# A change to a kernel

A Trainium2 kernel in raw Bass. Each change is traced through the code before it is run; then its result is given, and at the end why.

## The inputs

From the reference program:

~~~python
D_MODEL = 1024
BATCH = 1
SEQ = 256
DEPTH = 1
HEAD_DIM = 64
MOBA_HEADS = 8
NSA_HEADS = 8
NSA_KV_HEADS = 2
NSA_GROUP = NSA_HEADS // NSA_KV_HEADS
MIX_WIDTH = (MOBA_HEADS + NSA_HEADS) * HEAD_DIM
MOBA_BLOCK = 256
MOBA_TOPK = 3
NSA_CMP_LEN = 32
NSA_CMP_STRIDE = 16
NSA_SLC_BLOCK = 64
NSA_SLC_TOPN = 16
NSA_WINDOW = 512
NSA_BRANCHES = 3
N_EXPERTS = 32
TOP_K = 4
D_FF = D_MODEL
SWIGLU_LIMIT = 7.0
SWIGLU_ALPHA = 1.702
MOE_ROW_BLOCK = 256
Q_BLOCK = 64
RMS_EPS = 1e-5
NEG_BIG = -1e30
NSA_GATE_COLS = NSA_BRANCHES * NSA_HEADS
IN_COLS = 3 * MOBA_HEADS * HEAD_DIM + NSA_HEADS * HEAD_DIM + 2 * NSA_BRANCHES * NSA_KV_HEADS * HEAD_DIM + NSA_GATE_COLS
kernel_name = 'hybrid_moba_nsa_moe_alibi'
_drawn_inputs = setup_inputs
def setup_inputs(seed: int = 0) -> dict:
    key = jax.random.key(seed)
    k = jax.random.split(key, 20)
    hd, L = HEAD_DIM, NSA_CMP_LEN
    def nrm(kk, shape, scale):
        return jax.random.normal(kk, shape, jnp.float32) * scale
    return {
        'x': nrm(k[0], (BATCH, SEQ, D_MODEL), 1.0),
        'attn_norm_g': 1.0 + nrm(k[1], (DEPTH, D_MODEL), 0.02),
        'w_in': nrm(k[2], (DEPTH, D_MODEL, IN_COLS), D_MODEL ** -0.5),
        'cmp_pe_k': nrm(k[3], (DEPTH, L, hd), 0.1),
        'cmp_pe_v': nrm(k[4], (DEPTH, L, hd), 0.1),
        'cmp_w1_k': nrm(k[5], (DEPTH, L * hd, hd), (L * hd) ** -0.5),
        'cmp_w2_k': nrm(k[6], (DEPTH, hd, hd), hd ** -0.5),
        'cmp_w1_v': nrm(k[7], (DEPTH, L * hd, hd), (L * hd) ** -0.5),
        'cmp_w2_v': nrm(k[8], (DEPTH, hd, hd), hd ** -0.5),
        'w_out': nrm(k[9], (DEPTH, MIX_WIDTH, D_MODEL), MIX_WIDTH ** -0.5),
        'ffn_norm_g': 1.0 + nrm(k[10], (DEPTH, D_MODEL), 0.02),
        'w_router': nrm(k[11], (DEPTH, D_MODEL, N_EXPERTS), D_MODEL ** -0.5),
        'b_router': nrm(k[12], (DEPTH, N_EXPERTS), 0.01),
        'w_up': nrm(k[13], (DEPTH, N_EXPERTS, D_MODEL, 2 * D_FF), D_MODEL ** -0.5),
        'b_up': nrm(k[14], (DEPTH, N_EXPERTS, 2 * D_FF), 0.01),
        'w_down': nrm(k[15], (DEPTH, N_EXPERTS, D_FF, D_MODEL), D_FF ** -0.5),
        'b_down': nrm(k[16], (DEPTH, N_EXPERTS, D_MODEL), 0.01),
        'final_norm_g': 1.0 + nrm(k[17], (D_MODEL,), 0.02),
    }
def setup_inputs(seed=0):
    import zlib
    import numpy as np
    out = dict(_drawn_inputs(seed))
    spreads = {}
    factors = {'cmp_pe_k': 3.153, 'b_up': 8.0, 'b_down': 8.0, 'final_norm_g': 2.872}
    for name, (base, spread) in spreads.items():
        noise = np.random.default_rng([zlib.crc32(name.encode()), seed]).standard_normal(out[name].shape)
        drawn = base * np.exp(spread * noise) if base else spread * noise
        out[name] = __import__('jax').numpy.asarray(drawn.astype(out[name].dtype))
    for name, factor in factors.items():
        out[name] = (out[name] * factor).astype(out[name].dtype)
    return out
~~~

## The kernel

This version passes the check below. Parts that the changes do not touch are left out, as marked.

~~~python
from contextlib import ExitStack
import concourse.bass as bass
from concourse import mybir
P = 128
ALU = mybir.AluOpType
ACT = mybir.ActivationFunctionType
AX = mybir.AxisListType
F32 = mybir.dt.float32
I32 = mybir.dt.int32
U32 = mybir.dt.uint32
ds = bass.ds
TOK = 64
# ... lines 13 to 17 left out
def hybrid_layer(nc, x, attn_norm_g, w_in, cmp_pe_k, cmp_pe_v, cmp_w1_k, cmp_w2_k, cmp_w1_v, cmp_w2_v, w_out,
                 ffn_norm_g, w_router, b_router, w_up, b_up, w_down, b_down, final_norm_g, out):
    _, S, D = x.shape
    E = w_router.shape[2]
    F = w_down.shape[2]
    HD = 64
# ... lines 24 to 49 left out
    UP_UNITS = 4
    DOWN_UNITS = 2
    EXPERT_UNITS = UP_UNITS + DOWN_UNITS
# ... lines 53 to 63 left out
    job_at = {n: i for i, n in enumerate(jobs)}
    last_job_of_chunk = {"vn": "vn1", "nq": "nq1", "kk": "kcvc", "mv": "mv1", "mq": "mq1", "mk": "mk3"}
    ctx = ExitStack()
    with ctx:
        def sb(name, shape, dt=F32):
            return ctx.enter_context(nc.sbuf_tensor(name, shape, dt))
        def sem(name):
            return ctx.enter_context(nc.semaphore(name))
        ps = ctx.enter_context(nc.psum_tensor("ps", [P, 8, 512], F32))
# ... lines 73 to 91 left out
        xt = sb("xt", [P, NT, D])
# ... lines 93 to 98 left out
        sq_sum = sb("sq_sum", [P, 6, 4])
        ms = sb("ms", [P, 6])
        root = sb("root", [P, 6])
        rstd = sb("rstd", [P, 6])
        eps = sb("eps", [P, 1])
# ... lines 104 to 107 left out
        at = [0]
        BUP_AT = 2680
        def carve(n, *dims):
            a = work[:, at[0]:at[0] + n]
            at[0] += n
            assert at[0] <= WORK
# ... lines 114 to 136 left out
        at[0] = BUP_AT
        R = [carve(2 * LP * 15, 2, LP, 15) for _ in range(2)]
        hx = carve(64)
        assert at[0] <= BUP_AT + 1024
# ... lines 141 to 148 left out
        attention_end = at[0]
        at[0] = 0
# ... lines 151 to 153 left out
        yv = carve(512)
# ... lines 155 to 160 left out
        WT = work[2 * E:3 * E, at[0] - 144:at[0] + 112]
        top = carve(16, 2, 8)
        top4 = carve(16, 2, 8)
        splits = [None, work[:, at[0]:at[0] + P]]
# ... lines 165 to 171 left out
        assert at[0] == BUP_AT
        bup = carve(1024)
        bd = bup[2 * E:3 * E]
        sel = carve(64)
        eye2 = carve(32)
        pcol = carve(2)
        pm = carve(128, 2, 64)
# ... lines 179 to 184 stand in the diff
        more_k = carve(MORE)
        flag = carve(MORE)
        nflag = carve(1)
        rank = carve(MORE)
        iota_o = carve(NOV)
        split0 = work[:, at[0]:at[0] + P]
# ... lines 191 to 197 left out
        at[0] = max(at[0], attention_end)
        pw = carve(256, 2, 128)
        wr = pw.rearrange("p n t -> p (n t)").rearrange("p (k e) -> p k e", e=E)
        cT = carve(256, 2, 128)
        br = cT[:, 0, 0:E]
        prmT = cT[:, 1, 0:48]
# ... lines 204 to 211 left out
        XG, XTB = 0, 1
# ... lines 213 to 217 left out
        OUT = [[4, 5], [6, 7]]
# ... lines 219 to 224 left out
        last_half_in = {u: sem(f"last_half_in{u}") for u in (3, 5)}
# ... lines 226 to 244 left out
        squared = [sem(f"squared{h}") for h in range(2)]
        rooted = sem("rooted")
        dve_chain = sem("dve_chain")
        ms_ready = sem("ms_ready")
        rstd_ready = sem("rstd_ready")
# ... lines 250 to 315 left out
        a_ready = sem("a_ready")
        aT_done = sem("aT_done")
        aT_read = sem("aT_read")
        down_used = sem("down_used")
        y_read = sem("y_read")
        cT_done = sem("cT_done")
# ... lines 322 to 327 stand in the diff
        x_v = x.rearrange("o (n p) d -> (o n) p d", p=P)
        out_v = out.rearrange("o (n p) d -> (o n) p d", p=P)
        win_v = w_in.rearrange("o (k p) n -> p (o k) n", p=P)
        up_v = w_up.rearrange("o e (u p j) f -> (o e) u p (j f)", p=P, j=4)
        down_v = w_down.rearrange("o e (p j) d -> (o e) p (j d)", p=P)
        def win_unit(c, k):
# ... lines 334 to 361 left out
        def single(g):
            return extra[:, :] if g in EXTRAS else ring[:, slot_of(g), :]
        def same_place(g):
            return [f for f in range(EXPERT_UNITS * E)
# ... lines 366 to 368 left out
        def loaded_by(g):
            return once_in[UNITS] if g in EXTRAS else place_in[slot_of(g)]
        def arrivals(last):
            return sum(2 if UNITS <= g < HALF_END else 1 for g in same_place(last)
                       if UNITS <= g <= last and not EXPERT_UNITS * PAIRED <= g < EXPERT_UNITS * LATE)
        def single_in(g):
            if g < UNITS:
                return once_in[g], 32 if g in (0, 6, 8, UNITS - 1) else 16
            return loaded_by(g), 16 * arrivals(g)
        def pair_at(c, i):
            return (slot_of(EXPERT_UNITS * LOOPED) // 2 + 3 * c + i) % PAIRS
# ... lines 380 to 385 left out
        def _(sp):
            for n in range(NT):
                sp.dma_start(xt[:, n, :], x_v[n]).then_inc(x_in[n], 16)
            def load_win(c, half, lo, n, at):
                k = slice(4 * half, 4 * half + 4)
                place = ring[:, spot(CHUNKS.index(c)), 0:KD * chunk_width[c]].rearrange("p (k n) -> p k n", k=KD)
                sp.dma_start(place[:, k, at:at + n], win_v[:, k, lo:lo + n]).then_inc(win_in[c][half], 16)
            nq = ring[:, spot(CHUNKS.index("nq")), :].rearrange("p (k n) -> p k n", k=KD)
            for q in range(4):
                k = slice(2 * q, 2 * q + 2)
# ... lines 396 to 409 left out
            def load_unit(e, u, place, loaded):
                part = slice(u % 2 * UNIT, u % 2 * UNIT + UNIT)
                if u < UP_UNITS:
                    sp.dma_start(place, up_v[ds(e, 1), u // 2].rearrange("a p f -> p (a f)")[:, part])\
                      .then_inc(loaded, 16)
                else:
                    sp.dma_start(place, down_v[ds(e, 1)].rearrange("a p f -> p (a f)")[:, part])\
                      .then_inc(loaded, 16)
            def half_of(place, half):
                return place[:, half * UNIT // 2:(half + 1) * UNIT // 2]
            def load_half(e, u, half, at, loaded):
                part = slice(u % 2 * UNIT + half * UNIT // 2, u % 2 * UNIT + (half + 1) * UNIT // 2)
                rows = up_v[ds(e, 1), u // 2] if u < UP_UNITS else down_v[ds(e, 1)]
                sp.dma_start(at, rows.rearrange("a p f -> p (a f)")[:, part]).then_inc(loaded, 16)
            def load_pair(e, i, place, loaded):
                if i < 2:
                    sp.dma_start(place, up_v[ds(e, 1), i].rearrange("a p f -> p (a f)")).then_inc(loaded, 16)
                else:
                    sp.dma_start(place, down_v[ds(e, 1)].rearrange("a p f -> p (a f)")).then_inc(loaded, 16)
# ... lines 429 to 436 left out
            for u, c in enumerate(CHUNKS):
                if c == "mv":
                    load_half(1, 2, 0, half_of(single(8), 0), once_in[8])
# ... lines 440 to 444 left out
                if u == 0:
                    load_half(0, 0, 0, half_of(single(0), 0), once_in[0])
                    load_half(1, 5, 1, half_of(single(UNITS + 1), 1), place_in[spot(0)])
                else:
                    load_unit(0, u, single(u), once_in[u])
            def used(g):
                b, u = g // EXPERT_UNITS, g % EXPERT_UNITS
                if u < UP_UNITS:
                    sp.wait_ge(up_used, b * UP_UNITS + u + (b > 0))
                else:
                    sp.wait_ge(down_used, b * DOWN_UNITS + u - UP_UNITS + 1)
            sp.wait_ge(job_done, job_at["om10"] + 1)
            load_half(1, 0, 0, half_of(single(6), 0), once_in[6])
            sp.wait_ge(job_done, job_at["om11"] + 1)
            load_half(1, 0, 1, half_of(single(6), 1), once_in[6])
            sp.wait_ge(pv_done, NSLOT)
            load_unit(1, 1, single(7), once_in[7])
            load_half(1, 2, 1, half_of(single(8), 1), once_in[8])
            load_half(0, 0, 1, aside, once_in[0])
            sp.wait_ge(half_done, 3)
            load_half(1, 3, 0, half_of(single(9), 0), once_in[9])
            sp.wait_ge(half_done, 5)
            load_half(1, 3, 1, half_of(single(9), 1), once_in[9])
# ... lines 468 to 471 left out
            load_half(1, 5, 0, half_of(single(UNITS + 1), 0), place_in[spot(0)])
            sp.wait_ge(first_half_used, 2)
            load_half(2, 0, 0, half_of(single(UNITS + 2), 0), place_in[spot(1)])
            used(1)
            load_half(2, 0, 1, half_of(single(UNITS + 2), 1), place_in[spot(1)])
            def half_used(g):
                b, u = g // EXPERT_UNITS, g % EXPERT_UNITS
                if u < UP_UNITS:
                    sp.wait_ge(first_half_used, b * UP_UNITS + u + 1)
                else:
                    sp.wait_ge(first_down_used, b * DOWN_UNITS + u - UP_UNITS + 1)
            for g in range(UNITS + 3, HALF_END):
                half_used(user_of_place(g))
                load_half(g // EXPERT_UNITS, g % EXPERT_UNITS, 0, half_of(single(g), 0), loaded_by(g))
                used(user_of_place(g))
                load_half(g // EXPERT_UNITS, g % EXPERT_UNITS, 1, half_of(single(g), 1), loaded_by(g))
            for g in range(HALF_END, PAIRED * EXPERT_UNITS):
                used(user_of_place(g))
                load_unit(g // EXPERT_UNITS, g % EXPERT_UNITS, single(g), loaded_by(g))
            def load_pairs(b, c):
                for i in range(3):
                    if i == 0:
                        sp.wait_ge(up_used, b * UP_UNITS + (4 - 2 * UP_UNITS))
                    elif i == 1:
                        sp.wait_ge(down_used, b * DOWN_UNITS + (2 - 2 * DOWN_UNITS))
                    else:
                        sp.wait_ge(up_used, b * UP_UNITS + (2 - UP_UNITS))
                    load_pair(b, i, pair_place(pair_at(c, i)), pair_in[pair_at(c, i)])
            for b in range(PAIRED, LOOPED):
                for i in range(3):
                    used(user_of_place(EXPERT_UNITS * b + 2 * i + 1))
                    load_pair(b, i, pair_place(pair_at(b - LOOPED, i)), pair_in[pair_at(b - LOOPED, i)])
            with sp.Fori(0, (LATE - LOOPED) // CYCLE) as m:
                for r in range(CYCLE):
                    load_pairs(m * CYCLE + (LOOPED + r), r)
            for b in range(LATE - (LATE - LOOPED) % CYCLE, LATE):
                load_pairs(b, (b - LOOPED) % CYCLE)
# ... lines 509 to 515 stand in the diff
                    load_unit(b, u, single(g), loaded_by(g))
            used(EXTRAS[-1])
            sp.dma_start(gfin, final_norm_g.rearrange("(o d) -> o d", o=1).partition_broadcast(P)
                         .rearrange("p o d -> p (o d)")).then_inc(gfin_in, 16)
            sp.wait_ge(ovi_ready, 1)
            more = sp.value_load(ovi[0:1, 2 * NOV:2 * NOV + 1], min_val=0, max_val=NOV)
            with sp.If(more > 0):
                with sp.Fori(0, more) as o:
                    e = sp.value_load(ovi[0:1, ds(o, 1)], min_val=0, max_val=E - 1)
                    sp.wait_ge(down_used, o * DOWN_UNITS + E * DOWN_UNITS)
                    for u in range(EXPERT_UNITS):
                        load_unit(e, u, ring[:, spot(6 + u), :], place_in[spot(6 + u)])
            for half in range(2):
                h = slice(512 * half, 512 * half + 512)
# ... lines 530 to 535 left out
        def _(pool):
# ... lines 537 to 542 left out
            pool.memset(eps[:], EPS).then_inc(ident_ready, 1)
# ... lines 544 to 593 left out
        def _(act):
# ... lines 595 to 600 left out
            act.activation(root[:, 5:6], ident[:, 0:1], ACT.Sqrt)
            def square(n):
                act.wait_ge(x_in[n], 16)
                act.activation(xs[:, n, :], xt[:, n, :], ACT.Square, accum_out=sq_sum[:, n, 0:1]).then_inc(squared[0], 1)
            def take_root(j):
                act.wait_ge(ms_ready, j - 1)
                act.activation(root[:, j:j + 1], ms[:, j:j + 1], ACT.Sqrt, scale=1.0 / D, bias=eps[:]).then_inc(rooted, 1)
# ... lines 608 to 610 left out
            for k in range(4, 8):
                t = act.activation(xT[:, k, 0:P], ps[:, XB[1], (k - 4) * P:(k - 3) * P], ACT.Copy, scale=gaT[:, k:k + 1])
            t.then_inc(xT_ready[1], 1)
            square(1)
            act.wait_ge(squared[0], 2)
            act.activation(root[:, 0:2], sq_sum[:, 0:2, 0], ACT.Sqrt, scale=1.0 / D, bias=eps[:]).then_inc(rooted, 2)
            def read_job(name):
# ... lines 618 to 622 left out
                if kind in ("mq", "nq"):
                    t = act.activation((mqT if kind == "mq" else nqT)[:, 2 * n:2 * n + 2, :], pair, ACT.Copy,
                                       scale=-HD ** -0.5)
                elif name == "mk0":
                    t = act.activation(mkT[:, 0:2, :], pair, ACT.Copy)
                elif kind == "mk":
                    t = act.activation(mkT[:, n, :], b[:, 0:S], ACT.Copy)
                elif kind == "mv":
                    t = act.activation(mv[:, n, :], b, ACT.Copy)
                elif kind == "ks":
                    t = act.activation(kT, pair, ACT.Copy)
                elif kind == "vn":
                    act.activation(vn[:, n, :], b[:, 0:256], ACT.Copy)
                    t = act.activation(gtmp[:, n, :], b[:, 256:280], ACT.Exp, scale=-1.0)
                elif kind == "cm":
                    act.wait_ge(const_ready, 7)
                    for g in range(G):
                        k = slice(g * HD, (g + 1) * HD)
                        act.activation(kcT[k, 16 * g:16 * g + NC], b[k, 0:NC], ACT.Copy)
                    for g in range(G):
                        for r in range(2):
                            k = slice(64 * g + 32 * r, 64 * g + 32 * r + 32)
                            t = act.activation(vc[k, r, g * HD:(g + 1) * HD], b[k, HD + g * HD:HD + (g + 1) * HD],
                                               ACT.Copy)
                elif kind == "ct":
                    t = act.activation(pcT, pair, ACT.Copy)
# ... lines 649 to 653 left out
            def exp_z(s, m):
                q = (s % 2) * 2 + m
                act.wait_ge(z_done, 2 * s + m + 1)
                act.activation(z[:, q, 0:P], z[:, q, 0:P], ACT.Exp, bias=zmin[:, q, 0:1], scale=-1.0,
                               accum_out=zsum[:, q, 0:1])
                act.activation(z[:, q, P:3 * P], z[:, q, P:3 * P], ACT.Exp, bias=zmin[:, q, 1:2], scale=-1.0,
                               accum_out=zsum[:, q, 1:2]).then_inc(exp_done, 1)
            def read_pT(s, m):
# ... lines 662 to 664 left out
                act.activation(pT[:, m, :], ps[:, TB[m], 0:3 * P], ACT.Copy).then_inc(pT_read, 1)
            for s in range(NSLOT + 1):
                if s == NSA_SLOTS + 1:
                    act.wait_ge(cpv_done, 1)
                    act.activation(oT[:, 2:4, :], ps[:, OB[1], :].rearrange("p (k q) -> p k q", k=2), ACT.Copy)\
# ... lines 670 to 675 left out
                if s == NSLOT - 1:
                    act.wait_ge(pv_done, NSLOT - 2)
                    act.activation(oT[:, 4:6, :], ps[:, OB[0], :].rearrange("p (k q) -> p k q", k=2), ACT.Copy)\
                       .then_inc(moba01_read, 1)
                for name in jobs_of_slot.get(s, []):
# ... lines 681 to 686 left out
                    if name == "cm1":
                        act.wait_ge(gelu_t, 1)
                        act.activation(hsq[:, 0:30], ht[:, 0:30], ACT.Exp, scale=-2.0 * 0.7978845608028654)\
                           .then_inc(gelu_exp, 1)
                    if name == "cs":
                        act.wait_ge(cz_ready, 1)
                        act.activation(cz_h[:, :, :, 0:NC], cz_h[:, :, :, 0:NC], ACT.Exp, scale=-1.0)\
                           .then_inc(cexp_done, 1)
            act.wait_ge(pv_done, NSLOT)
            act.activation(oT[:, 7, :], ps[:, SB[1], 0:S], ACT.Copy).then_inc(moba3_read, 1)
            act.activation(root[:, 5:6], ident[:, 0:1], ACT.Sqrt)
            for a in range(4):
                act.activation(eye2[a * E:a * E + E, :], ident[a * E:a * E + E, a * E:a * E + E], ACT.Copy)\
                   .then_inc(eye2_ready, 1)
            act.wait_ge(eye2_ready, 4)
            act.activation(sel[0:2 * E], eye2[0:2 * E, 0:1].broadcast_to([2 * E, TOK]), ACT.Copy).then_inc(sel_ready, 1)
            def square_part(j, part, n, lo, hi):
                if j == 3:
                    act.wait_ge(squared[0], 3 + part)
                act.activation(dump[part][:, 0:hi - lo], xt[:, n, lo:hi], ACT.Square, accum_out=sq_sum[:, j, part:part + 1])\
                   .then_inc(squared[0], 1)
            def read_x2T(n, k0, k1, bank, turned):
                act.wait_ge(xT_ps, turned)
                act.activation(x2T[:, k0:k1, n * P:(n + 1) * P],
                               ps[:, bank, 0:(k1 - k0) * P].rearrange("p (k q) -> p k q", q=P), ACT.Copy)\
# ... lines 712 to 718 left out
            take_root(2)
# ... lines 720 to 727 left out
            act.activation(splits[1], ps[:, COLUMNS[1], P:2 * P], ACT.Copy).then_inc(columns_read[1], 1)
            take_root(3)
            act.wait_ge(td_ready, 1)
            act.activation(texp, tdiff, ACT.Exp).then_inc(te_ready, 1)
            def read_xg(b):
                act.wait_ge(xg_done, b + 1)
                act.activation(xg.rearrange("q (j p) -> q j p", j=4),
                               ps[:, XG, :].rearrange("q (p j) -> q j p", j=4), ACT.Copy)\
                   .then_inc(xg_read, 1)
# ... lines 737 to 743 stand in the diff
                act.activation(cT, ps[:, XG, 0:256].rearrange("p (n q) -> p n q", n=2), ACT.Copy).then_inc(cT_read, 1)
                act.wait_ge(aT_done, b + 1)
# ... lines 746 to 753 stand in the diff
                   .then_inc(sel_ready, 1)
            act.wait_ge(xg_done, 1)
            for i in range(2):
                act.activation(xg.rearrange("q (j p) -> q j p", j=4)[:, i::2],
                               ps[:, XG, :].rearrange("q (p j) -> q j p", j=4)[:, i::2], ACT.Copy)\
                   .then_inc((first_copied, xg_read)[i], 1)
            act.activation(root[:, 5:6], ident[:, 0:1], ACT.Silu)
# ... lines 761 to 763 left out
            read_rest(0, False)
            def run(i):
# ... lines 766 to 768 left out
                read_rest(i, True)
            with act.Fori(1, TAIL) as i:
                run(i)
            act.wait_ge(wT_done, 1)
            act.activation(WT, ps[2 * E:3 * E, XTB, 128:384], ACT.Copy).then_inc(wT_read, 1)
            with act.Fori(TAIL, E - 1) as i:
                run(i)
            act.wait_ge(last_swi, 1)
            act.activation(t2[:, :, 0:64], t1[:, :, 0:64], ACT.Silu, scale=ALPHA).then_inc(last_sig, 1)
# ... lines 778 to 784 stand in the diff
                with act.Fori(0, more) as o:
                    e = act.value_load(ovi[0:1, ds(o, 1)], min_val=0, max_val=E - 1)
                    select(o + E, e)
                    read_xg(o + E)
                    silu(o + E)
                    read_rest(o + E, True)
# ... lines 791 to 809 stand in the diff
                act.wait_ge(scaled_by_g, half + 1)
                act.activation(xs[:, 0, h], xs[:, 0, h], ACT.Copy, scale=rstd[:, 4:5]).then_inc(fin_act, 1)
        @block.tensor
        def _(pe):
            def warm(n):
                for _ in range(n):
# ... lines 816 to 819 left out
            def transposes(src, n, ks, bank):
                for i, k in enumerate(ks):
# ... lines 822 to 851 left out
            def job(name):
# ... lines 853 to 859 left out
                elif kind in ("mq", "mk"):
# ... lines 861 to 863 left out
                elif kind == "mv":
                    t = along(b, "mv", int(name[2]), 0, 512)
                elif name == "nq0":
                    for k in range(KD):
# ... lines 868 to 874 left out
                        for a in range(2):
                            for g in range(G):
                                t = pe.matmul(b[g * HD:(g + 1) * HD, a * S:(a + 1) * S],
                                              win_unit("nq", k)[:, g * S + a * HD:g * S + (a + 1) * HD], xT[:, k, :],
                                              start=(k == 0 and a == 0), stop=(k == KD - 1), skip_group_check=True)
                elif name == "nq1":
                    for a in range(2):
                        o = (2 + a) * HD
                        for k in range(KD):
                            x_k = normed(k)
                            for g in range(G):
                                t = pe.matmul(b[g * HD:(g + 1) * HD, a * S:(a + 1) * S],
                                              win_unit("nq", k)[:, g * S + o:g * S + o + HD], x_k,
                                              start=(k == 0), stop=(k == KD - 1), skip_group_check=True)
                elif kind == "kc":
                    for a in range(2):
                        t = across(b[:, a * S:(a + 1) * S], "kk", lambda w: w[:, a * P:(a + 1) * P])
                elif kind == "ks":
                    for a in range(2):
                        t = across(b[:, a * S:(a + 1) * S], "kk", lambda w: w[:, (2 + a) * P:(3 + a) * P])
                elif kind == "vn":
                    t = along(b[:, 0:280], "vn", int(name[2]), 0, 280)
                elif name == "cm1":
                    pe.wait_ge(cmpw_in, 64)
                    pe.wait_ge(r_ready, 4)
                    for c in range(LP):
                        for i, w in enumerate((w1k, w1v)):
                            t = pe.matmul(b[i * HD:(i + 1) * HD, 0:30], w[:, c, :], R[i][:, :, c, :],
                                          start=(c == 0), stop=(c == LP - 1), skip_group_check=True)
                elif name == "cm2":
# ... lines 905 to 911 left out
                elif kind == "cs":
# ... lines 913 to 917 left out
                elif kind == "ct":
# ... lines 919 to 923 left out
                elif kind == "om":
# ... lines 925 to 961 left out
            def values(s):
# ... lines 963 to 966 left out
                first = slots[s] in (("slc", 0), ("slc", 2), ("moba", 0), ("moba", 2), ("moba", 3))
                for m in range(2):
                    pe.matmul(out_of(s, m), head_of(s, m)[2](0), pT[:, m, 0:S], start=first, stop=True,
                              skip_group_check=True)
                for m in range(2):
                    t = pe.matmul(out_of(s, m)[:, P:S], head_of(s, m)[2](1), pT[:, m, S:S + P], start=False, stop=True,
                                  skip_group_check=True)
                t.then_inc(pv_done, 1)
            def compressed_values():
                wait_job_read(pe, "ct")
                for j in range(HG):
                    t = pe.matmul(ps[:, OB[j // 2], (j % 2) * S:(j % 2) * S + S], vc[:, j % 2, :], pcT[:, j // 2, :],
                                  start=False, stop=True, skip_group_check=True)
# ... lines 980 to 998 left out
            def columns(n, ks, ready, end):
                pe.wait_ge(x2T_ready, ready)
                for k in ks:
                    g = k % 4 * E
                    t = pe.matmul(ps[g:g + E, COLUMNS[n], P:2 * P], wr[:, k, :], x2T[:, k, n * P:(n + 1) * P],
                                  start=(k < 4), stop=(k + 4 >= end), skip_group_check=True)
                return t
            def route(n, ks, ready):
                pe.wait_ge(x2T_ready, ready)
                for k in ks:
                    pe.matmul(ps[:, LOGITS[n], 0:E], x2T[:, k, n * P:(n + 1) * P], wr[:, k, :],
                              start=(k == ks[0]), stop=False, skip_group_check=True)
            def fold(n, start):
                pe.wait_ge(columns_read[n], 1)
                pe.wait_ge(eye2_ready, 4)
                pe.matmul(ps[:, LOGITS[n], 0:E], splits[n], eye2[:, :], start=start, stop=True, skip_group_check=True)\
                  .then_inc(logits_done, 1)
            def keep_warm(n):
                for _ in range(n):
                    pe.matmul(ps[:, OUT[0][0], 0:P], ident[:, :], ones[:], start=True, stop=True)
            def gather_tile(n):
                for h in range(2):
                    t = pe.matmul(ps[h * 64:(h + 1) * 64, XG, :], pm[:, n, :], xt[:, n, h * 512:(h + 1) * 512],
                                  start=(n == 0), stop=(n == 1), skip_group_check=True)
                return t
            def gather(b, first=False):
                pe.wait_ge(pm_ready, b + 1)
                if not first:
                    pe.wait_ge(y_read, b - 1)
# ... lines 1028 to 1030 left out
            def gather_turn(b):
                pe.wait_ge(xg_read, b + 1)
                for j in range(4):
                    t = pe.transpose(ps[:, XTB, j * P:(j + 1) * P], xg[:, j * P:(j + 1) * P], ident[:, :])
                t.then_inc(xgT_done, 1)
            def up_bias(b, prev):
                pe.wait_ge(sel_ready, b + 1)
                if prev:
                    pe.wait_ge(aT_read, b * 2)
                for a in range(2):
                    for h in range(2):
                        t = pe.matmul(UP[h * 64:h * 64 + 64, a, :], sel[a * E:a * E + E],
                                      bup[a * E:a * E + E, :].rearrange("e (p h x) -> e p h x", h=2, x=8)[:, :, h, :],
                                      start=True, stop=False, skip_group_check=True)
                t.then_inc(bias_used, 1)
            def up_first(unit):
                for i, k in enumerate((0, 2, 3, 4, 5, 6, 7, 1)):
                    if i < 3:
                        pe.wait_ge(first_xgT, i + 1)
                    elif k == 5:
                        pe.wait_ge(xgT_read, 1)
                    row = aside if k == 1 else unit(k // 2)[:, k % 2 * 2 * F:(k % 2 + 1) * 2 * F]
                    row = row.rearrange("k (p h x) -> k p h x", h=2, x=8)
                    for a in range(2):
                        for h in range(2):
                            t = pe.matmul(UP[h * 64:h * 64 + 64, a, :], xgT[:, k, :], row[:, a * 64:(a + 1) * 64, h, :],
                                          start=False, stop=(k == 1), skip_group_check=True)
                    t.then_inc(first_half_used if k % 2 == 0 else up_used, 1)
            def up(b, prev, unit, last=False, halves=False):
                up_bias(b, prev)
                pe.wait_ge(xgT_read, b + 1)
                for u in range(UP_UNITS):
                    w = unit(u)
                    for j in range(2):
                        k = 2 * u + j
                        if last and k == KD - 1:
                            pe.wait_ge(last_half_in[u], 16)
                        row = w[:, j * 2 * F:(j + 1) * 2 * F].rearrange("k (p h x) -> k p h x", h=2, x=8)
                        for a in range(2):
                            for h in range(2):
                                t = pe.matmul(UP[h * 64:h * 64 + 64, a, :], xgT[:, k, :],
                                              row[:, a * 64:(a + 1) * 64, h, :],
                                              start=False, stop=(k == KD - 1), skip_group_check=True)
                            if last and k == KD - 1 and a == 0:
                                t.then_inc(half_up, 1)
                        if halves and j == 0:
                            t.then_inc(first_half_used, 1)
                    t.then_inc(up_used, 1)
            def combine_turn(b, ahead):
                pe.wait_ge(pw_ready, b + 1)
                pe.wait_ge(xg_read, b + 1 + ahead)
                for n in range(NT):
                    t = pe.transpose(ps[:, XG, n * P:(n + 1) * P], pw[:, n, :], ident[:, :])
                t.then_inc(cT_done, 1)
            def act_turn(b):
                pe.wait_ge(a_ready, b + 1)
                for j in range(4):
# ... lines 1088 to 1101 stand in the diff
                                          w[:, j * D + h * 512:j * D + (h + 1) * 512],
                                          start=(u == 0 and j == 0), stop=(u == DOWN_UNITS - 1 and j == 3),
                                          skip_group_check=True)
# ... lines 1105 to 1119 stand in the diff
                    pe.wait_ge(pair_in[i], pair_loaded(m, c, u // 2))
                    return ring[:, 2 * i + u % 2, :]
                return unit
            def in_singles(b):
                def unit(u):
                    pe.wait_ge(*single_in(EXPERT_UNITS * b + u))
                    return single(EXPERT_UNITS * b + u)
                return unit
            def run(b, unit, table_read=None, halves=False):
                up(b, True, unit, halves=halves)
                gather(b + 1)
                combine(b - 1)
# ... lines 1132 to 1136 left out
                down(b, unit, halves=halves)
            table = ps[:, XTB, :]
# ... lines 1139 to 1160 left out
            def down_bias():
                pe.wait_ge(late_in, 16)
                for n in range(NT):
                    for h in range(2):
                        pe.matmul(ps[:, OUT[n][h], :], WT[:, n * P:(n + 1) * P], bd[:, h * 512:(h + 1) * 512],
                                  start=False, stop=True, skip_group_check=True)
            def residual():
                for n in range(NT):
                    for h in range(2):
                        pe.matmul(ps[:, OUT[n][h], :], ident[:, :], xt[:, n, h * 512:(h + 1) * 512],
                                  start=False, stop=True, skip_group_check=True)
# ... lines 1172 to 1179 left out
            columns(0, range(0, 4), 1, 8)
            columns(0, range(4, 8), 2, 8).then_inc(columns_done, 1)
# ... lines 1182 to 1185 left out
            columns(1, range(0, 4), 3, 6)
# ... lines 1187 to 1191 left out
            columns(1, range(4, 6), 4, 6).then_inc(columns_done, 1)
# ... lines 1193 to 1204 left out
            for i, j in enumerate((0, 2, 3, 1)):
# ... lines 1206 to 1210 left out
            gather(1, first=True)
# ... lines 1212 to 1214 left out
            down(0, in_singles(0), halves=True)
            up(1, True, in_singles(1), halves=True)
            gather(2)
            combine(0, first=True)
# ... lines 1219 to 1221 left out
            down(1, in_singles(1), halves=True)
            for b in range(2, LOOPED):
                run(b, in_singles(b) if b < PAIRED else in_pairs(0, b - LOOPED), halves=b < HALVED)
# ... lines 1225 to 1230 left out
                    down_bias()
                if b == TAIL + 3:
                    residual()
                run(b, in_pairs((b - LOOPED) // CYCLE, (b - LOOPED) % CYCLE) if b < LATE else in_singles(b), table_read)
            last = in_singles(E - 1)
            up(E - 1, True, last, last=True)
# ... lines 1237 to 1244 stand in the diff
                    def over(u):
                        late = max(f for f in range(EXPERT_UNITS * E) if f not in EXTRAS and slot_of(f) == spot(6 + u))
                        pe.wait_ge(place_in[spot(6 + u)], o * 16 + (16 + 16 * arrivals(late)))
                        return ring[:, spot(6 + u), :]
                    gather(o + E)
                    gather_turn(o + E)
# ... lines 1251 to 1253 left out
                    down(o + E, over)
                    combine(o + E)
        @block.vector
        def _(dve):
# ... lines 1258 to 1262 left out
            def mean(j, parts, k=2):
                for h, count in parts:
                    dve.wait_ge(squared[h], count)
                dve.tensor_reduce(ms[:, j:j + 1], sq_sum[:, j, 0:k], AX.X, ALU.add).then_inc(ms_ready, 1)
            def invert(j):
                dve.wait_ge(rooted, j + 1)
                dve.reciprocal(rstd[:, j:j + 1], root[:, j:j + 1]).then_inc(rstd_ready, 1)
                dve.wait_ge(rstd_ready, j + 1)
            def add(n, half, bank):
                h = slice(512 * half, 512 * half + 512)
                return dve.tensor_tensor(xt[:, n, h], ps[:, bank, :], xt[:, n, h], ALU.add)
# ... lines 1274 to 1282 left out
            for k in range(7):
                w = 1 << k
                link(dve.tensor_scalar(cols[:, w:2 * w], cols[:, 0:w], float(w), None, ALU.add))
            link(dve.transpose(lane, cols[:, 0:32]))
            for q in range(1, 4):
                part = lane[32 * q:32 * q + 32, 0:1]
                link(dve.tensor_scalar(part, part, 32.0 * q, None, ALU.add))
# ... lines 1290 to 1295 left out
            dve.wait_ge(rooted, 2)
            dve.reciprocal(rstd[:, 0:2], root[:, 0:2]).then_inc(rstd_ready, 2)
            dve.wait_ge(rstd_ready, 2)
            dve.tensor_tensor(rdiag, ident[:].unsqueeze(1).broadcast_to([P, NT, P]),
                              rstd[:, 0:2].unsqueeze(2).broadcast_to([P, NT, P]), ALU.mult).then_inc(rdiag_ready, 1)
# ... lines 1301 to 1314 left out
            def gelu_tail():
                dve.wait_ge(gelu_exp, 1)
                link(dve.tensor_scalar(hsq[:, 0:30], hsq[:, 0:30], 1.0, None, ALU.add))
                link(dve.reciprocal(hsq[:, 0:30], hsq[:, 0:30]))
                k = slice(0, HD)
                dve.tensor_tensor(hTk[k, 0:30], hsq[k, 0:30], hx[k, 0:30], ALU.mult).then_inc(gelu_done, 1)
                dve.wait_ge(const_ready, 7)
                k = slice(HD, 2 * HD)
# ... lines 1323 to 1328 left out
            def compressed_softmax():
# ... lines 1330 to 1332 left out
                link(dve.tensor_reduce(csum, cv, AX.X, ALU.add))
                link(dve.tensor_scalar(csum, csum, 1e-30, None, ALU.max))
                link(dve.reciprocal(crec, csum))
# ... lines 1336 to 1342 left out
            def shift(s, m):
# ... lines 1344 to 1350 left out
                dve.tensor_tensor_reduce(z[:, q, 0:P], b[:, 0:P], tabs[:, i, P:2 * P], 1.0, 3e38,
                                         ALU.add, ALU.min, zmin[:, q, 0:1])
                dve.tensor_tensor_reduce(z[:, q, P:3 * P], b[:, P:3 * P], tabs[:, i, :], 1.0, 3e38,
                                         ALU.add, ALU.min, zmin[:, q, 1:2]).then_inc(z_done, 1)
# ... lines 1355 to 1368 left out
            for s in range(NSLOT + 1):
# ... lines 1370 to 1392 left out
                for name in jobs_of_slot.get(s, []):
# ... lines 1394 to 1431 left out
                    if name[:2] == "om":
                        dve.wait_ge(job_done, j + 1)
                        add(int(name[2]), int(name[3]), PJ[j % 2]).then_inc(read, 1)
# ... lines 1435 to 1471 left out
            dve.tensor_tensor_reduce(dump[1][:, 256:512], xt[:, 1, 768:1024], xt[:, 1, 768:1024], 1.0, 0.0,
                                     ALU.mult, ALU.add, sq_sum[:, 3, 2:3]).then_inc(squared[1], 1)
# ... lines 1474 to 1497 left out
            def swiglu(b):
                dve.wait_ge(up_used, b * UP_UNITS + UP_UNITS)
# ... lines 1500 to 1503 left out
                dve.scalar_tensor_tensor(out=av, in0=t3, scalar=1.0, in1=t2, op0=ALU.add, op1=ALU.mult)\
                   .then_inc(a_ready, 1)
            def swiglu_last(b):
                lo, hi = slice(0, 64), slice(64, P)
# ... lines 1508 to 1511 left out
                dve.wait_ge(up_used, b * UP_UNITS + UP_UNITS)
# ... lines 1513 to 1516 left out
                dve.scalar_tensor_tensor(out=av[:, :, lo], in0=t3[:, :, lo], scalar=1.0, in1=t2[:, :, lo],
                                         op0=ALU.add, op1=ALU.mult).then_inc(last_swi, 1)
# ... lines 1519 to 1521 left out
                dve.scalar_tensor_tensor(out=av[:, :, hi], in0=t3[:, :, hi], scalar=1.0, in1=t2[:, :, hi],
                                         op0=ALU.add, op1=ALU.mult).then_inc(a_ready, 1)
            def read_aT(b):
                dve.wait_ge(aT_done, b + 1)
                dve.tensor_scalar(aT[:, 2:4, :], UP[:, 1, 0:256].rearrange("p (a q) -> p a q", a=2), 1.0 / ALPHA, None,
                                  ALU.mult)\
                   .then_inc(aT_read, 1)
            for i, j in enumerate((0, 2, 3, 1)):
                dve.wait_ge(*((first_turned, i + 1) if i < 3 else (xgT_done, 1)))
                dve.tensor_tensor(xgT.rearrange("p (h j) t -> p j h t", h=2)[:, j],
# ... lines 1532 to 1536 left out
            link(dve.tensor_reduce(tsum, texp, AX.X, ALU.add))
            link(dve.reciprocal(trec, tsum))
# ... lines 1539 to 1563 left out
            def over_counts():
                dve.wait_ge(table_done, 1)
                link(dve.tensor_copy(cnt[0:E], ps[0:E, XTB, 64:65]))
                link(dve.tensor_tensor(flag[0:E], cnt[0:E].broadcast_to([E, MORE]), more_k[0:E], ALU.is_gt))
                dve.tensor_reduce(nflag[0:E], flag[0:E], AX.X, ALU.add).then_inc(nflag_ready, 1)
            def over_ranks():
                dve.wait_ge(table_done, 2)
                link(dve.tensor_copy(cnt[0:E], ps[0:E, XTB, 0:1]))
                link(dve.tensor_scalar(rank[0:E], more_k[0:E], 1.0 / CAP, -1.0, ALU.mult, ALU.add))
                link(dve.tensor_scalar(rank[0:E], rank[0:E], cnt[0:E], None, ALU.add))
# ... lines 1574 to 1577 left out
                link(dve.tensor_reduce(Rk[0:E], Rsel[0:E].rearrange("p k i -> p i k"), AX.X, ALU.add))
# ... lines 1579 to 1581 left out
                dve.tensor_reduce(Rb[0:E], Rsel[0:E].rearrange("p k i -> p i k"), AX.X, ALU.add)\
                   .then_inc(rsel_ready, 2)
            def over_list():
                dve.wait_ge(table_done, 3)
                link(dve.tensor_copy(ovt, ps[:, XTB, 64:65 + 2 * NOV]))
# ... lines 1587 to 1590 left out
            for i, step in enumerate((over_counts, over_ranks, over_list)):
# ... lines 1592 to 1602 left out
            with dve.If(more > 0):
                with dve.Fori(0, more) as o:
# ... lines 1605 to 1612 left out
                    weigh(o + E, e, lambda n: pcol[:, n:n + 1])
                    read_xgT(o + E)
                    swiglu(o + E)
                    read_aT(o + E)
                    dve.wait_ge(comb_done, o + E + 1)
            def total(n, half):
# ... lines 1619 to 1625 stand in the diff
                dve.scalar_tensor_tensor(out=xs[:, 1, h], in0=total(1, half), scalar=rstd[:, 5:6],
# ... lines 1627 to 1637 stand in the diff
        'ffn_norm_g', 'w_router', 'b_router', 'w_up', 'b_up', 'w_down', 'b_down', 'final_norm_g']
def kernel(**inputs):
    import numpy as _np
    import concourse.bacc as _bacc
    from concourse import mybir as _mybir
    from concourse.bass_utils import run_bass_kernel_spmd as _run
# ... lines 1644 to 1654 left out
~~~

## The check

Each version is built for the chip and then run in the instruction-level simulator with its race detector on. The run must end, and the outputs must be finite and agree with the reference within bounds. A version can fail by a data race, a semaphore race, a deadlock, NaN or inf, wrong values, a read of memory that it has not written, or a refusal by the build. The simulator fills memory that was never written with NaN and refuses most reads of bytes that still belong to an earlier tile.

## Change 1, to the kernel above

~~~diff
--- before.py
+++ after.py
@@ -179,6 +179,7 @@
         xg = carve(512)
         aT = yv.rearrange("p (a b) -> p a b", a=4)
         xgT = carve(512, 8, 64)
+        y_last = xgT.rearrange("p k t -> p (k t)")
         dump = [xg, xgT.rearrange("p a b -> p (a b)")]
         cnt = carve(1)
         ecol = carve(1)
@@ -322,6 +323,8 @@
         cT_read = sem("cT_read")
         comb_done = sem("comb_done")
         half_summed = sem("half_summed")
+        piece_done = sem("piece_done")
+        piece_read = sem("piece_read")
         scaled_by_g = sem("scaled_by_g")
         fin_act = sem("fin_act")
         fin_dve = sem("fin_dve")
@@ -509,7 +512,12 @@
             for g in range(EXPERT_UNITS * LATE, EXPERT_UNITS * E):
                 b, u = g // EXPERT_UNITS, g % EXPERT_UNITS
                 used(user_of_place(g))
-                if b == E - 1 and u in last_half_in:
+                if b == E - 1 and u == EXPERT_UNITS - 1:
+                    for half, loaded in enumerate((loaded_by(g), last_half_in[u])):
+                        columns = slice(half * 512, half * 512 + 512)
+                        sp.dma_start(single(g).rearrange("p (j d) -> p j d", j=4)[:, :, columns],
+                                     down_v[b].rearrange("p (j d) -> p j d", j=8)[:, 4:8, columns]).then_inc(loaded, 16)
+                elif b == E - 1 and u in last_half_in:
                     load_half(b, u, 0, half_of(single(g), 0), loaded_by(g))
                     load_half(b, u, 1, half_of(single(g), 1), last_half_in[u])
                 else:
@@ -737,7 +745,7 @@
             def silu(b):
                 act.wait_ge(swi, b * 2 + 1)
                 act.activation(t2, t1, ACT.Silu, scale=ALPHA).then_inc(sig_done, 1)
-            def read_rest(b, prev):
+            def read_rest(b, prev, last=False):
                 act.wait_ge(cT_done, b + 1)
                 if prev:
                     act.wait_ge(comb_done, b)
@@ -746,8 +754,14 @@
                 act.activation(aT[:, 0:2, :], UP[:, 0, 0:256].rearrange("p (a q) -> p a q", a=2), ACT.Copy,
                                scale=1.0 / ALPHA)\
                    .then_inc(aT_read, 1)
+                if last:
+                    act.wait_ge(piece_done, 1)
+                    act.activation(y_last[:, 0:256], ps[:, XG, 0:256], ACT.Copy).then_inc(piece_read, 1)
                 act.wait_ge(down_used, b * DOWN_UNITS + DOWN_UNITS)
-                act.activation(yv, ps[:, XG, :], ACT.Copy).then_inc(y_read, 1)
+                if last:
+                    act.activation(y_last[:, 256:512], ps[:, XTB, 0:256], ACT.Copy).then_inc(y_read, 1)
+                else:
+                    act.activation(yv, ps[:, XG, :], ACT.Copy).then_inc(y_read, 1)
             def select(b, e):
                 act.wait_ge(bias_used, b)
                 act.activation(sel[0:2 * E], eye2[0:2 * E, ds(e, 1)].broadcast_to([2 * E, TOK]), ACT.Copy)\
@@ -778,7 +792,7 @@
             act.wait_ge(swi, (E - 1) * 2 + 1)
             act.activation(t2[:, :, 64:P], t1[:, :, 64:P], ACT.Silu, scale=ALPHA).then_inc(sig_done, 1)
             act.activation(root[:, 5:6], ident[:, 0:1], ACT.Sqrt)
-            read_rest(E - 1, True)
+            read_rest(E - 1, True, last=True)
             act.wait_ge(ovi_ready, 1)
             more = act.value_load(ovi[0:1, 2 * NOV:2 * NOV + 1], min_val=0, max_val=NOV)
             with act.If(more > 0):
@@ -791,19 +805,17 @@
                     act.wait_ge(comb_done, o + E + 1)
                 act.activation(root[:, 5:6], ident[:, 0:1], ACT.Sqrt)
             def square_sum(n, half, out):
-                if (n, half) != (1, 1):
-                    act.wait_ge(half_summed, 2 * n + half + 1)
-                else:
-                    act.wait_ge(comb_done, E)
                 act.activation(out, ps[:, OUT[n][half], :], ACT.Square, accum_out=sq_sum[:, 4 + n, half:half + 1])\
                    .then_inc(squared[0], 1)
             flat = work[:, 0:3 * 512].rearrange("p (a b) -> p a b", a=3)
+            act.wait_ge(half_summed, 1)
             square_sum(0, 0, flat[:, 0, :])
-            square_sum(0, 1, flat[:, 1, :])
-            square_sum(1, 0, flat[:, 2, :])
-            take_root(4)
-            square_sum(1, 1, dump[1])
-            take_root(5)
+            square_sum(1, 0, flat[:, 1, :])
+            act.wait_ge(comb_done, E)
+            square_sum(0, 1, flat[:, 2, :])
+            square_sum(1, 1, dump[0])
+            act.wait_ge(ms_ready, 3)
+            act.activation(root[:, 4:6], ms[:, 4:6], ACT.Sqrt, scale=1.0 / D, bias=eps[:]).then_inc(rooted, 1)
             act.wait_ge(rstd_ready, 5)
             for half in range(2):
                 h = slice(512 * half, 512 * half + 512)
@@ -1088,14 +1100,12 @@
                     t = pe.transpose(UP[:, j // 2, (j % 2) * P:(j % 2 + 1) * P], av[:, j, :],
                                      ident[:, :])
                 t.then_inc(aT_done, 1)
-            def down(b, unit, last=False, halves=False):
+            def down(b, unit, halves=False):
                 pe.wait_ge(aT_read, b * 2 + 2)
                 pe.wait_ge(cT_read, b + 1)
                 for u in range(DOWN_UNITS):
                     w = unit(UP_UNITS + u)
                     for j in range(4):
-                        if last and (u, j) == (1, 2):
-                            pe.wait_ge(last_half_in[UP_UNITS + u], 16)
                         for h in range(2):
                             t = pe.matmul(ps[h * 64:(h + 1) * 64, XG, :],
                                           aT[:, j, u * 64:u * 64 + 64],
@@ -1105,15 +1115,47 @@
                         if halves and j == 1:
                             t.then_inc(first_down_used, 1)
                     t.then_inc(down_used, 1)
-            def combine(b, first=False, last=False):
+            def combine(b, first=False):
                 pe.wait_ge(y_read, b + 1)
                 for n in range(NT):
                     for h in range(2):
                         t = pe.matmul(ps[:, OUT[n][h], :], cT[h * 64:(h + 1) * 64, n, :], yv[h * 64:(h + 1) * 64, :],
                                       start=first, stop=True, skip_group_check=True)
-                        if last and (n, h) != (1, 1):
-                            t.then_inc(half_summed, 1)
                 t.then_inc(comb_done, 1)
+            def down_last(unit):
+                def products(w, u, j, piece):
+                    for q in range(2):
+                        at = j * D + piece * 512 + q * 256
+                        t = pe.matmul(ps[q * 64:(q + 1) * 64, (XG, XTB)[piece], 0:256], aT[:, j, u * 64:u * 64 + 64],
+                                      w[:, at:at + 256], start=(u == 0 and j == 0), stop=(u == 1 and j == 3),
+                                      skip_group_check=True)
+                    return t
+                pe.wait_ge(aT_read, E * 2)
+                pe.wait_ge(cT_read, E)
+                w = unit(UP_UNITS)
+                for j in range(4):
+                    for piece in range(2):
+                        t = products(w, 0, j, piece)
+                t.then_inc(down_used, 1)
+                w = unit(UP_UNITS + 1)
+                for j in range(4):
+                    t = products(w, 1, j, 0)
+                t.then_inc(piece_done, 1)
+                pe.wait_ge(last_half_in[UP_UNITS + 1], 16)
+                for j in range(4):
+                    t = products(w, 1, j, 1)
+                t.then_inc(down_used, 1)
+            def combine_last():
+                for piece in range(2):
+                    if piece == 0:
+                        pe.wait_ge(piece_read, 1)
+                    else:
+                        pe.wait_ge(y_read, E)
+                    for n, q in ((0, 0), (1, 1), (0, 1), (1, 0)):
+                        t = pe.matmul(ps[:, OUT[n][piece], q * 256:q * 256 + 256], cT[q * 64:q * 64 + 64, n, :],
+                                      y_last[q * 64:q * 64 + 64, piece * 256:piece * 256 + 256],
+                                      start=False, stop=True, skip_group_check=True)
+                    t.then_inc((half_summed, comb_done)[piece], 1)
             def in_pairs(m, c):
                 def unit(u):
                     i = pair_at(c, u // 2)
@@ -1237,8 +1279,8 @@
             combine(E - 2)
             combine_turn(E - 1, 0)
             act_turn(E - 1)
-            down(E - 1, last, last=True)
-            combine(E - 1, last=True)
+            down_last(last)
+            combine_last()
             more = pe.value_load(ovi[0:1, 2 * NOV:2 * NOV + 1], min_val=0, max_val=NOV)
             with pe.If(more > 0):
                 with pe.Fori(0, more) as o:
@@ -1619,7 +1661,7 @@
                 return ps[:, OUT[n][half], :]
             def scale_by_g(half):
                 h = slice(512 * half, 512 * half + 512)
-                dve.wait_ge(squared[0], 7 + half)
+                dve.wait_ge(squared[0], 7 + 2 * half)
                 dve.tensor_tensor(xs[:, 0, h], total(0, half), gfin[:, h], ALU.mult).then_inc(scaled_by_g, 1)
             def finish(half):
                 h = slice(512 * half, 512 * half + 512)
@@ -1627,11 +1669,12 @@
                                          in1=gfin[:, h], op0=ALU.mult, op1=ALU.mult).then_inc(fin_dve, 1)
             dve.wait_ge(gfin_in, 16)
             scale_by_g(0)
-            mean(4, ((0, 8),))
             scale_by_g(1)
-            invert(4)
-            mean(5, ((0, 10),))
-            invert(5)
+            dve.wait_ge(squared[0], 10)
+            dve.tensor_reduce(ms[:, 4:6], sq_sum[:, 4:6, 0:2], AX.X, ALU.add).then_inc(ms_ready, 1)
+            dve.wait_ge(rooted, 5)
+            dve.reciprocal(rstd[:, 4:6], root[:, 4:6]).then_inc(rstd_ready, 1)
+            dve.wait_ge(rstd_ready, 5)
             finish(0)
             finish(1)
 _INS = ['x', 'attn_norm_g', 'w_in', 'cmp_pe_k', 'cmp_pe_v', 'cmp_w1_k', 'cmp_w2_k', 'cmp_w1_v', 'cmp_w2_v', 'w_out',
~~~

### Trace

1. Hunks in order.
 - `y_last`: a flat 512-column view of `xgT`, the same bytes as `dump[1]`.
 - Two new semaphores, `piece_done` and `piece_read`.
 - SP: the last unit (b=E-1, u=5) is loaded as two column halves of all four j rows, on `loaded_by(g)` and `last_half_in[5]`.
 - ACT `read_rest(last=True)`: reads XG 0:256, then XTB 0:256, into `y_last`.
 - ACT tail: new square order, one wait on `half_summed`, the last square writes `dump[0]`, one Sqrt over two columns.
 - PE: `down` and `combine` lose `last`; `down_last` and `combine_last` are added and called.
 - DVE: `scale_by_g` waits 7 and 9; one reduce and one reciprocal cover columns 4:6.

2. DMA shapes. `down_v` is `(o e) p (j d)` with F=1024, so j=8 and d=1024. Unit 5 has u % 2 = 1, which is elements 4096:8192 and thus j 4:8; the new source `[:, 4:8, columns]` is that part. The destination is `[P,4,512]`, the source `[P,4,512]`. Columns 0:512 signal the place semaphore by 16. `arrivals(g)` counts one for this unit, as it did for the old first half. Columns 512:1024 signal `last_half_in[5]` by 16, waited as 16 in `down_last`. `used(user_of_place(g))` precedes both.

3. Does PE read weights that have not landed? `w = unit(UP_UNITS + 1)` waits for columns 0:512. Piece 0 reads `at = j*1024 + q*256`, width 256: for j=0, 0:512; for j=3, 3072:3584. Only columns 0:512 of each row are touched. Piece 1 starts at j*1024+512 and follows `pe.wait_ge(last_half_in[UP_UNITS + 1], 16)`. The second DMA may write while piece 0 is read, but at interleaved, disjoint bytes. Such interleaving across engines is already present where ACT writes `t2[:, :, 64:P]` while DVE may use the low columns.
 The unit 3 path in `up` still waits `last_half_in[3]`.

4. PSUM groups in `down_last`. Piece 0 goes to XG (bank 0), piece 1 to XTB (bank 1). With q=0 the output is partitions 0:64, with q=1 it is 64:128. `start` is true at u=0, j=0 once per q and bank. The Trainium skill's PSUM page says a start clears the bank over the written 32-partition quadrants only, so q=1 does not clear q=0, and pieces are in separate banks. Then j=1..3 and u=1 accumulate: eight products each. Correct sums.

5. Is XG free at that time? It held the cT transposes; `pe.wait_ge(cT_read, E)` closes it. Is XTB free? Its last content is `gather_turn(E-1)`, read by DVE into `xgT`; `up(E-1)` waits `xgT_read` E earlier on PE. The table and WT uses precede that turn in the pipeline; their exact waits are partly left out.

6. ACT reads. `piece_done` is on the final piece 0 matmul, and matmuls complete in program order. ACT then reads XG while PE writes XTB: different banks. The second read waits `down_used` 2E, which is the last piece 1 matmul; `down_last` gives exactly two increments, so the 2E total stands for SP and ACT.

7. Can writing `y_last` destroy something live? `xgT` is read by `up(E-1)`, earlier on PE than `piece_done`. `aT` aliases `yv` and is still being read by piece 1 when ACT copies piece 0; `y_last` is not `yv`, so nothing is overwritten. Both halves of `y_last` are written (0:256, 256:512) before their reads, ordered by `piece_read` 1 and `y_read` E.

8. `combine_last` arithmetic. Row group q, piece p holds y columns p*512+q*256. The target is `OUT[n][piece]`, columns q*256. The four (n,q) pairs cover both n and both q, each once. `cT[q*64:...]` matches the rows of `y_last`, and the old code used both copies of cT with the same tokens. `start=False` adds to the bank, as the earlier rounds did.

9. Row tiles. Formerly `combine` wrote `OUT[n][h]` from row group h; now each bank receives both groups. The PSUM page warns that writes from different row tiles to one bank and quadrant may collide. The order is (0,0), (1,1), (0,1), (1,0): adjacent instructions of different row groups hit different banks, 4+3*... no, by bank for piece 0: 4, 6, 4, 6. The third uses row group 64, the same as the second, so it queues behind the second, which began after the first and has equal length. The fourth (group 0) follows the first on group 0 and targets bank 6, last written by the second, which the third has already queued behind. A near-boundary overlap on silicon is not excluded by a semaphore, but starts and ends are ordered and streams of equal length are done by then. This remains a modest risk.

10. ACT tail banks. `half_summed` 1 comes after the four piece 0 matmuls, all into banks 4 and 6. ACT squares banks 4 and 6 while PE writes 5 and 7. Then `comb_done` E precedes 5 and 7. Removed waits: the per-bank `half_summed` 2 and 3; bank 5 is now under `comb_done` and bank 6 under `half_summed` 1. No bank is uncovered.

11. Scratch. `flat` is work 0:1536, over `t1`, `t2` and `t3`. At `half_summed` 1 all of `down_last` has completed on PE, and `act_turn` before it, so these are dead; `y_last`, `cT` lie above BUP_AT=2680. `dump[0]` is `xg`, 512 wide, last read by `gather_turn`, before `comb_done` E. `y_last` itself is no longer overwritten by the last square.

12. `squared[0]` counts: six before the tail. (0,0) makes 7, (1,0) 8, (0,1) 9, (1,1) 10. `scale_by_g(0)` waits 7 and reads bank 4 while ACT reads 6. `scale_by_g(1)` waits 9 and reads 5 while ACT reads 7. No bank is shared between ACT and DVE.

13. Norm chain. `ms_ready`: two from j=2,3, then 3; ACT waits 3. `rooted`: 2+1+1=4, then 5; DVE waits 5. `rstd_ready`: 4, then 5; both DVE and ACT wait 5. The reduce is `[P,2,2]` to `[P,2]`. One instruction writes both roots, so the single increment covers column 5 too. No printed wait asks for 6.

14. Overflow rounds. `gather(E)` waits `y_read` E-1, but `combine_last` has already waited for E, so XG and XTB are read out. `read_xgT(E)` writes over `y_last` only after `xgT_done`, posted on PE behind `combine_last`. `read_rest(E)` waits `comb_done` E before replacing cT. `combine(E)` waits `y_read` E+1. ACT's squares follow the If, after the last round's `comb_done`. SP waits `down_used` 2E before reloading places.

15. Deadlock check on the last round: PE piece 1 needs only the DMA; ACT needs `piece_done`, then `down_used`; PE then needs `piece_read` and `y_read`. No cycle. The two extra semaphores are a small growth; their total cannot be formed.

16. Weighing: no certain fault appears. The riskiest new access is ACT's write of `y_last` over `xgT` during the down product, closed by `act.wait_ge(piece_done, 1)` behind `up` in PE order. The alternating row groups in one OUT bank are the leftover doubt. The forecast is a pass.

Verdict before the run: it passes the check (chance of passing: 88 in 100).

### Result

The version failed with a data race.

~~~text
PsumBankConflict: PSUM bank conflict (core 0): PE WRITE(ps) and the earlier PE WRITE(ps) both use PSUM bank 4, partitions 0-31, and nothing orders them: the earlier instruction is PE instruction #2790 and engine PE is only synchronized with PE instructions through #2781. PSUM collision: two Tensor Engine matmuls from different row tiles (stationary operands at SBUF partitions 0 and 64, tiling mode 64x128) write the same PSUM bank quadrant (partitions 0-127 and 0-127) without ordering. The PE array runs different row tiles of one tiling mode concurrently; on trn2 this is NRT error 1004 (PSUM_COLLISION) at 4 or more fp32 columns per matmul and silently wrong sums at 1-2 columns.
Prior Instruction I-4056 :  PE Matmult wait:S[piece_read]>=1 out=[dt.float32@ps_set+2048:[[4096, 128], [1, 256]]] in=[dt.float32@work_set+4442:[[5656, 64], [1, 256]], dt.float32@work_set+5389:[[5656, 64], [1, 128]]] start_tensor_calc=False stop_tensor_calc=True tile_size=(64, 128) tile_position=(0, 0) 
Current Instruction I-4058 :  PE Matmult out=[dt.float32@ps_set+2304:[[4096, 128], [1, 256]]] in=[dt.float32@work_set+366426:[[5656, 64], [1, 256]], dt.float32@work_set+367373:[[5656, 64], [1, 128]]] start_tensor_calc=False stop_tensor_calc=True tile_size=(64, 128) tile_position=(64, 0) 
~~~

## Trying a fix

Step 9 left this doubt: in `combine_last`, I-4056 (row tile 0, pair (0,0)) and I-4058 (row tile 64, pair (0,1)) both write bank 4. Queueing does not order them. Bank 6 and piece 1's banks 5 and 7 need the same completion wait between pairs.

~~~diff
--- before.py
+++ after.py
@@ -1152,8 +1152,12 @@
                     else:
                         pe.wait_ge(y_read, E)
-                    for n, q in ((0, 0), (1, 1), (0, 1), (1, 0)):
+                    for i, (n, q) in enumerate(((0, 0), (1, 1), (0, 1), (1, 0))):
+                        if i == 2:
+                            pe.wait_ge(piece_done, piece + 2)
                         t = pe.matmul(ps[:, OUT[n][piece], q * 256:q * 256 + 256], cT[q * 64:q * 64 + 64, n, :],
                                       y_last[q * 64:q * 64 + 64, piece * 256:piece * 256 + 256],
                                       start=False, stop=True, skip_group_check=True)
+                        if i == 1:
+                            t.then_inc(piece_done, 1)
                     t.then_inc((half_summed, comb_done)[piece], 1)
             def in_pairs(m, c):
~~~

The second matmul of each piece raises `piece_done` to 2 and then 3, and PE waits for that before either bank changes row tile. ACT's wait for 1 precedes both increments through `piece_read`, so the reuse is no semaphore race. Earlier writes by `combine(E - 2)` are closed through `comb_done` and `cT_read`. The remaining risk is a fault hidden in left-out lines about XTB or the scratch, which seems small. Chance of passing: 88 in 100.

The patched version passed the check.

The run confirms that one wait per piece orders the row tiles in all four `OUT` banks; the patched version was not run on a chip. The patch cures the fault and keeps both pieces and the two-bank pairs. It gives up the overlap between the first and second pair of each piece. The third matmul also waits for the second, which writes another bank. No other printed place needs mending.

## Why change 1 failed

The rule comes from the Trainium skill's PSUM page and the message alike: two TensorE writes from different row tiles of one tiling mode into one bank and quadrant need software synchronisation, and disjoint columns do not help. Before the change, `combine` wrote `OUT[n][h]` from row group h, so no bank mixed row groups within one `combine`.

A chip could be harmed: the page measures error 1004 at 4 or more columns, and these matmuls have 256. The case here has another matmul between the two writes, and no run on a chip is shown, so whether these two would really meet is not measured; nothing orders them.

The trace in hindsight. Step 9 went wrong. It found the right place and the right warning, then closed it with "streams of equal length are done by then". That assumed the third matmul queues behind the second and that the second ends no earlier than the first. Program-order completion does not bar overlap: the Trainium skill's tensor page has matmuls of different row groups starting about 4 ns apart. Queueing behind the second does not help either: the same page lets a queued matmul start while the one before it still drains, so its place in the queue does not show that the first matmul's writes have landed. The printed `cT[q * 64:q * 64 + 64, n, :]`, the shared `OUT[n][piece]` and the absence of any wait among the four matmuls of a piece showed the fault beforehand. Step 16 then called the `y_last` write the riskiest access and left the row tiles as a doubt.

Step 3's comparison with `t2[:, :, 64:P]` proves nothing; the disjoint columns and the wait on `last_half_in` are what close it. Step 9 also carries a stray "4+3*..." fragment.

To carry over. When a change splits TensorE products so that stationary operands starting at different SBUF partitions (0 and 64 here) write one PSUM bank and quadrant in one tiling mode, require a completion wait or an explicit drain between those writes; disjoint columns, an interleaved matmul and queue order are not enough.
